# A change to a kernel

A Trainium2 kernel in Tile. Each change is traced through the code before it is run; then its result is given, and at the end why.

## The inputs

From the reference program:

~~~python
D_MODEL = 1024
BATCH = 1
SEQ = 256
DEPTH = 2
N_EVEN = (DEPTH + 1) // 2
N_ODD = DEPTH // 2
D_A = D_MODEL // 2
D_B = D_MODEL // 2
CONV_A = 31
CONV_B = 3
D_IN_EVEN = 2 * D_A + 3 * D_B
D_RNN = D_MODEL
RNN_BLOCK = 256
RNN_HEADS = D_RNN // RNN_BLOCK
CONV_C = 4
LRU_C = 8.0
N_EXPERTS = 16
N_EXPERT_GROUPS = 4
EXPERTS_PER_GROUP = N_EXPERTS // N_EXPERT_GROUPS
TOP_K = 2
D_EXPERT = D_MODEL
MOE_BLOCK = 128
LN_EPS = 1e-5
ALPHA = (2.0 * DEPTH) ** 0.25
BETA = (8.0 * DEPTH) ** -0.25
HEAD_DIM = 64
A_HEADS = 4
IDX_HEADS = 8
IDX_DIM = 64
DSA_TOPK_MAX = 256
DSA_IDX_SCALE = (IDX_HEADS ** -0.5) * (IDX_DIM ** -0.5)
B_HEADS = 4
MOBA_BLOCK = 256
MOBA_TOPK = 3
MOBA_Q_CHUNK = 64
C_HEADS = 8
Q_BLOCK = 128
D_FF = 2816
ROPE_THETA = 10000.0
RMS_EPS = 1e-6
A_WIDTH = A_HEADS * HEAD_DIM
B_WIDTH = B_HEADS * HEAD_DIM
C_WIDTH = C_HEADS * HEAD_DIM
MIX_WIDTH = A_WIDTH + B_WIDTH + C_WIDTH
IN_WIDTH = sum(IN_SIZES)
_drawn_inputs = setup_inputs
def setup_inputs(seed=0):
    out = dict(first_inputs(seed))
    for name, value in second_inputs(seed + 1).items():
        if name != "x":
            out[name + "_2"] = value
    return out
def setup_inputs(seed=0):
    import zlib
    import numpy as np
    out = dict(_drawn_inputs(seed))
    spreads = {}
    factors = {'even_a_ln_g': 2.682,
     'even_a_ln_b': 2.754,
     'odd_b_gate_a': 7.209,
     'odd_b_gate_x': 6.414,
     'a_q_norm_2': 6.952,
     'a_k_norm_2': 7.623,
     'b_q_norm_2': 7.714,
     'b_k_norm_2': 7.604,
     'c_q_norm_2': 6.119,
     'c_k_norm_2': 6.311}
    for name, (base, spread) in spreads.items():
        noise = np.random.default_rng([zlib.crc32(name.encode()), seed]).standard_normal(out[name].shape)
        drawn = base * np.exp(spread * noise) if base else spread * noise
        out[name] = __import__('jax').numpy.asarray(drawn.astype(out[name].dtype))
    for name, factor in factors.items():
        out[name] = (out[name] * factor).astype(out[name].dtype)
    return out
~~~

## The kernel

This version passes the check below. Parts that the changes do not touch are left out, as marked.

~~~python
from contextlib import ExitStack
import numpy as np
import concourse.bass as bass
import concourse.tile as tile
from concourse import mybir
F32 = mybir.dt.float32
F32R = mybir.dt.float32r
BF = mybir.dt.bfloat16
I32 = mybir.dt.int32
AF = mybir.ActivationFunctionType
OP = mybir.AluOpType
AX = mybir.AxisListType
PSUM = bass.MemoryType.PSUM
D = 1024
S = 256
KC = 8
D_FF = 2816
class Stream:
    def __init__(self, k):
        self.k, self.items, self.pools, self.free = k, [], {}, {}
        self.loaded, self.used, self.tiles, self.held, self.n = 0, 0, {}, [], 0
# ... lines 22 to 24 left out
    def add(self, items, where, extra=(), name=None):
# ... lines 26 to 31 left out
    def fill(self):
        while self.loaded < len(self.items):
            key, shape, parts, where = self.items[self.loaded]
# ... lines 35 to 57 left out
def cols(ap, c0, n, h=None):
# ... lines 59 to 77 left out
def rows(ap, r0, n):
    return ap[r0:r0 + n, :].rearrange("(c p) e -> p c e", p=128)
def split(k, w):
    nc = k.nc
    a, b = w.shape[1], w.shape[2]
    h, l = [k.split.tile([128, 1024], F32R, name=n)[:, :a * b].rearrange("p (a b) -> p a b", a=a) for n in ("wh", "wl")]
    with k.tc.high_priority(offset=k.prio):
        nc.scalar.activation(h, w, AF.Copy)
        nc.vector.tensor_tensor(l, w, h.bitcast(F32), OP.subtract)
# ... lines 87 to 92 left out
def transpose_half(k, src, xh, xl, tt, g):
    nc = k.nc
    p = k.ps.tile([128, 4, 128], F32, name="pB", bufs=4)
    for i in range(4):
        nc.tensor.transpose(p[:, i, :], src[:, i * 128:(i + 1) * 128], k.ident)
    h = xh[:, g * 4:g * 4 + 4, tt * 128:(tt + 1) * 128]
    l = xl[:, g * 4:g * 4 + 4, tt * 128:(tt + 1) * 128]
    nc.scalar.activation(h, p, AF.Copy)
    nc.vector.tensor_tensor(l, p, h.bitcast(F32), OP.subtract)
def rms_xT(k, x, gb):
    with k.tc.high_priority(offset=BPRIO):
        return rms_xT_(k, x, gb)
def rms_xT_(k, x, gb):
    nc = k.nc
    xh = k.act.tile([128, KC, S], F32R, name="xh")
    xl = k.act.tile([128, KC, S], F32R, name="xl")
    for tt in range(2):
        sq = [k.two.tile([128, 512], F32, name="sq", bufs=2) for _ in range(2)]
        ss = k.two.tile([128, 4], F32, name="ss", bufs=2)
# ... lines 112 to 115 left out
        nc.vector.tensor_scalar(ss[:, 2:3], ss[:, 2:3], 1.0 / D, 1e-6, OP.mult, OP.add)
        nc.gpsimd.tensor_tensor(ss[:, 3:4], ss[:, 2:3], k.mhalf, OP.pow)
        for g in range(2):
            e = slice(g * 512, (g + 1) * 512)
            nc.vector.scalar_tensor_tensor(sq[g], x[:, tt, e], ss[:, 3:4], gb[:, e], OP.mult, OP.mult)
# ... lines 121 to 133 left out
def stationary(k, key, xh, xl, nf, tag="pB"):
    P = [k.ps.tile([128, 2, S], F32, name=tag, bufs=4) for _ in range((nf + 1) // 2)]
    st = min(4, 1024 // (nf * 128))
    for half in range(2):
        v = k.ws.get(key + (half,))
        for c0 in range(0, 4, st):
            h, l = split(k, v[:, c0:c0 + st, :])
            for i in range(st):
                c = half * 4 + c0 + i
                for f in range(nf):
                    mm3(k, P[f // 2][:, f % 2, :], h[:, i, f * 128:(f + 1) * 128],
                        l[:, i, f * 128:(f + 1) * 128], xh[:, c, :], xl[:, c, :],
                        c == 0 and f % 2 == 0, c == KC - 1, skip_group_check=True)
        k.ws.done()
    return P
def ffn(k, tag, x, gb):
    with k.tc.tile_pool(name="ffn" + tag, bufs=2) as pool:
        return ffn_(k, tag, x, gb, pool)
def ffn_(k, tag, x, gb, pool):
    nc = k.nc
    k.prio = PRIOS["f"]
    xh, xl = rms_xT(k, x, gb)
    ng = 6
    nf = lambda g: 4 if g < 5 else 2
    Y = [[k.ps.tile([128, 512], F32, name="pA", bufs=4) for _ in range(2)] for _ in range(2)]
    H = {}
    def mm(g, f, tt, n, w, last=False):
# ... lines 161 to 174 left out
    def down_last():
        T = []
        for g in (ng - 2, ng - 1):
            for i in range(nf(g) // 2):
                v = k.ws.get((tag, "d", g, i))
                T += [(g, 2 * i + f, split(k, v[:, f:f + 1, :])) for f in range(2)]
        for tt in range(2):
            for n in range(2):
                for j, (g, f, w) in enumerate(T):
                    mm(g, f, tt, n, w, j == len(T) - 1)
# ... lines 185 to 187 left out
        for _ in range(len(T) // 2):
            k.ws.done()
    for g in range(ng):
        G = stationary(k, (tag, "g", g), xh, xl, nf(g))
# ... lines 192 to 196 left out
        for i in range(nf(g) // 2):
# ... lines 198 to 200 left out
            nc.scalar.activation(hh[:, 2 * i:2 * i + 2], s, AF.Copy)
            nc.vector.tensor_tensor(hl[:, 2 * i:2 * i + 2], s, hh[:, 2 * i:2 * i + 2].bitcast(F32),
                                    OP.subtract)
        H[g] = (hh, hl)
    down_last()
# ... lines 206 to 219 stand in the diff
    k.nc.sync.dma_start(b, k.rows_d[r:r + 1, :n].to_broadcast([128, n]))
    return b
H_W = [
    ("iq", [(384, 512)]),
# ... lines 224 to 238 left out
def moving(k, key, xh, xl, n):
    P = [k.ps.tile([128, 512], F32, name="pA", bufs=4) for _ in range(2)]
    for half in range(2):
        v = k.ws.get(key + (half,))
        for c0 in range(0, 4, 2):
            h, l = split(k, v[:, c0:c0 + 2, :])
            for i in range(2):
                c = half * 4 + c0 + i
                for tt in range(2):
                    t = slice(tt * 128, (tt + 1) * 128)
                    mm3(k, P[tt][:, :n], xh[:, c, t], xl[:, c, t], h[:, i, :], l[:, i, :], c == 0, c == KC - 1)
# ... lines 250 to 274 left out
def rope(k, pool, src, H, C, Sn, out, tmpn="rp"):
    nc = k.nc
    b = pool.tile([128, 8, 64], F32, name=tmpn, bufs=1)[:, :H]
    bc = lambda t: t[:, None, :].to_broadcast([128, H, t.shape[1]])
# ... lines 279 to 282 left out
def head_rstd(k, pool, src, H, rs, scl=None):
# ... lines 284 to 288 left out
    nc.gpsimd.tensor_tensor(rs, rs, k.mhalf[:, 0:1].to_broadcast([128, H]), OP.pow)
def heads_T(k, src, dst, tt):
    nc = k.nc
    H = src.shape[1]
    p = k.ps.tile([128, 4, 128], F32, name="pB", bufs=4)
    for j in range(H // 2):
        nc.tensor.transpose(p[:, j, :], src[:, 2 * j:2 * j + 2, :], k.ident)
    nc.scalar.activation(dst[:, :, tt * 128:(tt + 1) * 128], p[:, :H // 2], AF.Copy)
def qk(k, qT, kT, j0, qt, shared, nb=None):
    nc = k.nc
    n = (qt + 1) * 128
    P = [k.ps.tile([128, 2, S], F32, name="pB", bufs=4) for _ in range(2)]
    for j in range(2):
        for s in range(2):
            r = slice(64 * s, 64 * s + 64)
            o = P[s][:, j, :n]
            nc.tensor.matmul(o, qT[r, j0 + j, qt * 128:(qt + 1) * 128],
                             kT[r, 0 if shared else j0 + j, :n], start=j == 0, stop=nb is None,
                             skip_group_check=True)
    if nb is not None:
        for j in range(2):
            for s in range(2):
                h = 2 * (j0 + j) + s
                nc.tensor.matmul(P[s][:, j, :n], k.ident[:8, h:h + 1].to_broadcast([8, 128]), nb[:, :n],
                                 start=False, stop=True, skip_group_check=True)
    return P
def softmax_pv(k, pool, P, qt, masks, scl, V, O, j0, shared):
# ... lines 316 to 332 left out
    for kt in range(qt + 1):
        pp = k.ps.tile([128, 4, 128], F32, name="pB", bufs=4)
        for h in range(4):
            nc.tensor.transpose(pp[:, h, :], sm[:, h, kt * 128:(kt + 1) * 128], k.ident)
        nc.scalar.activation(pt[:, kt], pp, AF.Copy)
    for j in range(2):
        for kt in range(qt + 1):
            for s in range(2):
                h = 2 * j + s
                v = V[:, kt, 0 if shared else 2 * (j0 + j) + s, :]
                nc.tensor.matmul(O[j0 + j][64 * s:64 * s + 64, qt * 128:(qt + 1) * 128], v, pt[:, kt, h, :],
                                 start=kt == 0, stop=kt == qt, skip_group_check=True)
def hybrid(k, tag, x, gb, prm, cs):
    nc, tc = k.nc, k.tc
    with tc.tile_pool(name="hyb" + tag, bufs=1) as pool:
        def new(shape, name, dt=F32, bufs=1):
            return pool.tile(shape, dt, name=name, bufs=bufs)
# ... lines 350 to 363 left out
        for tt in range(2):
# ... lines 365 to 375 left out
        for tt in range(2):
# ... lines 377 to 398 left out
        pc = k.ps.tile([128, 512], F32, name="pB", bufs=4)
        nc.tensor.matmul(pc[:8, :S], lf[:, 0], k.upto, start=True, stop=False, skip_group_check=True)
        nc.tensor.matmul(pc[:8, 128:S], lf[:, 1], k.upto[:, :128], start=False, stop=True, skip_group_check=True)
        nck = new([8, S], "nck")
        nc.scalar.activation(nck, pc[:8, :S], AF.Copy, scale=-1.0)
        amask = new([128, 2, S], "amask")
        for qt in range(2):
# ... lines 406 to 429 left out
            nc.vector.tensor_scalar(am, wk[:, :n], -3.2e38, NEG, OP.is_gt, OP.mult)
            nc.vector.tensor_tensor(amask[:, qt, d], amask[:, qt, d], k.causal, OP.min)
        OH = new([128, 8, S], "oh", F32R)
        OL = new([128, 8, S], "ol", F32R)
        def out_split(c, o):
            nc.scalar.activation(OH[:, c], o, AF.Copy)
            nc.vector.tensor_tensor(OL[:, c], o, OH[:, c].bitcast(F32), OP.subtract)
        def attend(c0, qT, kT, j0, mask, scl, V, shared, nb=None, gate=None):
            po = k.ps.tile([128, 2, S], F32, name="pB", bufs=4)
# ... lines 439 to 452 left out
        T = {}
        for nm, gi in (("cq", 4), ("ck", 5)):
            P = moving(k, (tag, nm), xh, xl, 512)
            T[nm] = new([128, 4, S], "T4", bufs=2)
            for tt in range(2):
# ... lines 458 to 463 left out
                nc.vector.tensor_tensor(r, src, rs[:, :, None].to_broadcast([128, 8, 64]), OP.mult)
                nc.gpsimd.tensor_tensor(r, r, prm[:, None, gi * 64:gi * 64 + 64].to_broadcast([128, 8, 64]),
                                        OP.mult)
                heads_T(k, r, T[nm], tt)
        P = moving(k, (tag, "cv"), xh, xl, 512)
        cv = new([128, 2, 8, 64], "cv")
        for tt in range(2):
            nc.scalar.activation(cv[:, tt], hd(P[tt], 0, 8), AF.Copy)
        G = stationary(k, (tag, "cg"), xh, xl, 4, "pA")
# ... lines 473 to 476 left out
        for j0 in (0, 2):
            attend(4 + j0, T["cq"], T["ck"], j0, cm, None, cv, False, nck, [sg[:, j0], sg[:, j0 + 1]])
# ... lines 479 to 482 left out
        for tt in range(2):
# ... lines 484 to 489 left out
            nc.vector.tensor_tensor(r[:, 4:], r[:, 4:], rsb[:, tt, 4:, None].to_broadcast([128, 4, 64]), OP.mult)
# ... lines 491 to 494 left out
        for tt in range(2):
            nc.scalar.activation(bv[:, tt], hd(P[tt], 0, 4), AF.Copy)
# ... lines 497 to 500 left out
        out_proj(k, (tag, "o"), OUT_CH, OH, OL, 4, end)
    return x
ALPHA = 4.0 ** 0.25
NE = 16
CAP = 64
def layer_norm(k, z, gb, bb):
    with k.tc.high_priority(offset=BPRIO):
        return layer_norm_(k, z, gb, bb)
def layer_norm_(k, z, gb, bb):
    nc = k.nc
    for tt in range(2):
# ... lines 512 to 518 left out
        for g in range(2):
            y = z[:, tt, g * 512:(g + 1) * 512]
            e = slice(g * 512, (g + 1) * 512)
            nc.vector.scalar_tensor_tensor(y, y, mv[:, 0:1], gb[:, e], OP.subtract, OP.mult)
            nc.vector.scalar_tensor_tensor(y, y, mv[:, 3:4], bb[:, e], OP.mult, OP.add)
    return z
def moe_items(tag, w1, w3, w2):
    out = []
    for e in range(NE):
# ... lines 528 to 557 stand in the diff
                 (("lg", NE), ("pr", NE), ("sc", 8), ("sums", 24), ("gs", 11), ("gw", 11), ("gn", 4), ("g8", 8),
                  ("pm", NE + 6), ("wk", NE + 6), ("m8", 8), ("r8", 8), ("st", 12), ("mv", 6), ("c", NE))}
            for n, c0 in (("gs", 4), ("g8", 1), ("pm", NE), ("r8", 2)):
                v.memset(t[n][:, c0:], -5.0)
            self.T.append(t)
        self.M, self.G, self.POS = (k.one.tile([128, 2, NE], F32, name=n) for n in ("M", "G", "POS"))
        self.one = small(1, "one")
    def half(self, tt, n, rows):
# ... lines 566 to 568 left out
        t = self.T[tt]
        e = slice(n * 512, (n + 1) * 512)
        v.bn_stats(t["st"][:, n * 6:n * 6 + 6], z[:, tt, e])
        p = k.ps.tile([128, 4, 128], F32, name="pB", bufs=4)
        for i in range(4):
            nc.tensor.transpose(p[:, i, :], z[:, tt, (n * 4 + i) * 128:(n * 4 + i + 1) * 128], k.ident)
        nc.scalar.activation(self.xT[tt][:, n * 4:n * 4 + 4], p, AF.Copy)
        if n == 0 and tt == 0:
            self.pp = k.ps.tile([128, 5, NE], F32, name="pB", bufs=4)
        pl = self.pp[:, 3 + tt]
        for c in range(n * 4, n * 4 + 4):
            last = nc.tensor.matmul(pl, self.xT[tt][:, c], self.W[:, c], start=c == 0, stop=c == KC - 1,
                                    skip_group_check=True)
# ... lines 582 to 589 left out
        with k.tc.high_priority(offset=CPRIO):
# ... lines 591 to 593 left out
        zh, zl = self.zh, self.zl = [k.act.tile([128, 2, D], F32R, name=n) for n in ("xh", "xl")]
        for i in range(2):
            for g in range(2):
                e = slice(g * 512, (g + 1) * 512)
                y = z[:, i, e]
                m = self.T[i]["mv"]
                v.tensor_scalar(y, y, m[:, 0:1], m[:, 3:4], OP.subtract, OP.mult)
                with k.tc.issue_after(self.T[0]["exp"].ins), k.tc.issue_after(pow_.ins):
                    nc.scalar.activation(zh[:, i, e], y, AF.Copy)
                    nc.gpsimd.tensor_tensor(zl[:, i, e], y, zh[:, i, e].bitcast(F32), OP.subtract)
        with k.tc.high_priority(offset=CPRIO):
# ... lines 605 to 610 left out
        gb, bb = rows
        with k.tc.issue_after(last.ins):
            for i in range(2):
                for g in range(2):
                    e = slice(g * 512, (g + 1) * 512)
                    y = z[:, i, e]
                    v.scalar_tensor_tensor(y, y, ALPHA, gb[:, e], OP.mult, OP.mult)
                    v.scalar_tensor_tensor(y, bb[:, e], ALPHA, y, OP.mult, OP.add)
# ... lines 619 to 627 stand in the diff
        v = nc.vector
        t = self.T[tt]
        lg, pr, sc, sums, gs, gw, gn, g8, pm, wk, m8, r8, _, mv, c = list(t.values())[:15]
        q = lambda a: a.rearrange("p (g e) -> p g e", e=4)
# ... lines 632 to 646 left out
        v.tensor_scalar(gn, gw[:, 0:4], -9.0, -1.0, OP.is_equal, OP.add)
        v.tensor_tensor(q(pm[:, :NE]), gn[:, :, None].to_broadcast([128, 4, 4]), q(pr), OP.add)
        v.max(m8, pm[:, :NE])
        v.tensor_copy(r8[:, 0:2], m8[:, 0:2])
        v.match_replace(wk, r8, pm, -9.0)
        v.tensor_scalar(self.M[:, tt], wk[:, :NE], -9.0, None, OP.is_equal)
        v.tensor_tensor(sc[:, 6:7], m8[:, 0:1], m8[:, 1:2], OP.add)
        v.reciprocal(sc[:, 6:7], sc[:, 6:7])
        v.scalar_tensor_tensor(self.G[:, tt], pm[:, :NE], sc[:, 6:7], self.M[:, tt], OP.mult, OP.mult)
    def slots(self, tt):
        k = self.k
        nc = k.nc
# ... lines 659 to 666 stand in the diff
    for tt in range(2):
        nc.tensor.matmul(pp[:, 2], ones, M[:, tt], start=tt == 0, stop=tt == 1, skip_group_check=True)
    F = pool.tile([128, 3, NE], F32, name="F")
    cnt = pool.tile([128, NE], F32, name="cnt")
    nc.vector.tensor_copy(cnt, pp[:, 2])
    for i in range(3):
        nc.vector.tensor_scalar(F[:, i], cnt, float(CAP * (i + 1)), None, OP.is_gt)
    O = pool.tile([128, 3 * NE], F32, name="O")
    Ff = F.rearrange("p a b -> p (a b)")
    nc.vector.tensor_tensor_scan(O, k.upto[:, 128:128 + 3 * NE], Ff, 0.0, OP.mult, OP.add)
    nx = pool.tile([1, 1], I32, name="nx")
    nc.vector.tensor_copy(nx, O[0:1, 3 * NE - 1:])
    return Ff, O, nx
def gather(k, route, oh, n, out):
    xth, xtl = route.zh, route.zl
    gain, bias = (k.cp[c][:, route.l] for c in ("ln1_g", "ln1_b"))
    nc = k.nc
    per = 512 // n
    P = [k.ps.tile([128, per, n], F32, name="pA", bufs=4) for _ in range(KC // per)]
    for tt in range(2):
        for c in range(KC):
            o = P[c // per][:, c % per]
            f = slice(c * 128, (c + 1) * 128)
            nc.tensor.matmul(o, xth[:, tt, f], oh[tt], start=c % per == 0 and tt == 0, stop=False,
                             skip_group_check=True)
            nc.tensor.matmul(o, xtl[:, tt, f], oh[tt], start=False, stop=tt == 1, skip_group_check=True)
    for c in range(KC):
        nc.scalar.activation(out[:, c], P[c // per][:, c % per], AF.Identity, scale=gain[:, c:c + 1],
                             bias=bias[:, c:c + 1])
def expert(k, pool, xg, pos, gate, acc, get, done):
    nc = k.nc
    pst = k.ps.tile([128, S], F32, name="pB", bufs=4)
    for tt in range(2):
        nc.tensor.transpose(pst[:, tt * 128:(tt + 1) * 128], pos[tt].to_broadcast([128, 128]), k.ident)
    st = pool.tile([128, S], F32, name="st", bufs=1)
    nc.vector.tensor_scalar(st, pst, k.slot, None, OP.is_equal)
    Hs = {}
    for nm in "13":
        h = Hs[nm] = k.ps.tile([128, 512], F32, name="pB", bufs=4)
        for i in range(4):
            v = get(nm, i)
            for q in range(2):
                c = 2 * i + q
                for j in range(2):
                    nc.tensor.matmul(h[64 * j:64 * j + 64], xg[:, c], v[:, q, j * 512:(j + 1) * 512],
                                     start=c == 0, stop=c == KC - 1, skip_group_check=True)
            done()
    hb = pool.tile([128, 512], F32, name="hb", bufs=1)
    nc.scalar.activation(hb, Hs["1"], AF.Silu)
    nc.vector.tensor_tensor(hb, hb, Hs["3"], OP.mult)
    pt = k.ps.tile([128, 4, 128], F32, name="pB", bufs=4)
    for i in range(4):
        nc.tensor.transpose(pt[:, i], hb[:, i * 128:(i + 1) * 128], k.ident)
    hT = pool.tile([128, 4, 2, 64], F32, name="hT", bufs=1)
    nc.scalar.activation(hT.rearrange("p a b c -> p a (b c)"), pt, AF.Copy)
    y = k.ps.tile([128, 512], F32, name="pB", bufs=4)
    for i in range(4):
        v = get("2", i)
        for q in range(2):
            f = 2 * i + q
            for j in range(2):
# ... lines 728 to 734 stand in the diff
        for j in range(2):
            r = slice(64 * j, 64 * j + 64)
            nc.tensor.matmul(po[j], st[r, tt * 128:(tt + 1) * 128], ys[r], start=True, stop=True)
        for j in range(2):
            e = slice(j * 512, (j + 1) * 512)
            nc.vector.scalar_tensor_tensor(acc[:, tt, e], po[j], gate[tt], acc[:, tt, e], OP.mult, OP.add)
def moe(k, tag, x, route, rows, w1, w3, w2, ov_at=5):
    nc, tc = k.nc, k.tc
    with ExitStack() as ctx, ExitStack() as ctx_c:
        pool = ctx.enter_context(tc.tile_pool(name="moe" + tag, bufs=1, reuse_waits="tile"))
        ring_c = ctx_c.enter_context(tc.tile_pool(name="ringC" + tag, bufs=NC, side="right", reuse_waits="tile"))
        k.ws.pool("C", ring_c, NC)
        xgp = [pool]
        M, G, POS, pp = route.M, route.G, route.POS, route.pp
        acc = x
        def pick(e):
# ... lines 751 to 758 stand in the diff
        F, O, nx = overflow_blocks(k, pool, M, pp)
        def overflow(pool):
            n = nc.values_load(nx[0:1, 0:1], min_val=0, max_val=7)
            ctr = pool.tile([128, 1], F32, name="ctr")
            nc.vector.memset(ctr, 1.0)
            with tc.If(n > 0):
                with tc.For_i(0, n):
                    t = lambda nm, sh: pool.tile(sh, F32, name="v" + nm, bufs=1)
                    sel, b48, e16 = t("sel", [128, 48]), t("b48", [128, 48]), t("e16", [128, NE])
                    sc = t("sc", [128, 8])
                    nc.vector.scalar_tensor_tensor(sel, O, ctr, F, OP.is_equal, OP.mult)
# ... lines 770 to 778 left out
                    p16 = t("p16", [128, 2, NE])
                    oh = pool.tile([128, 2, CAP], F32R, name="voh")
                    for tt in range(2):
                        nc.vector.tensor_tensor(p16[:, tt], POS[:, tt], e16, OP.mult)
                        nc.vector.tensor_reduce(sc[:, 2 + tt:3 + tt], p16[:, tt], AX.X, OP.add)
                        nc.vector.tensor_tensor(sc[:, 2 + tt:3 + tt], sc[:, 2 + tt:3 + tt], sc[:, 1:2], OP.subtract)
                        nc.vector.tensor_tensor(p16[:, tt], G[:, tt], e16, OP.mult)
                        nc.vector.tensor_reduce(sc[:, 4 + tt:5 + tt], p16[:, tt], AX.X, OP.add)
                        nc.vector.tensor_tensor(oh[:, tt], k.iota64, sc[:, 2 + tt:3 + tt].to_broadcast([128, CAP]),
                                                OP.is_equal)
                    xg = pool.tile([128, KC, CAP], F32, name="vxg")
                    gather(k, route, [oh[:, 0], oh[:, 1]], CAP, xg)
                    er = nc.sync.value_load(ei[0:1, 0:1], min_val=0, max_val=NE - 1)
                    def get(nm, i):
                        src = {"1": w1, "3": w3, "2": w2}[nm]
                        v = pool.tile([128, 2, D], F32, name="vw", bufs=1)
# ... lines 795 to 797 left out
                    expert(k, pool, xg, [sc[:, 2:3], sc[:, 3:4]], [sc[:, 4:5], sc[:, 5:6]], acc, get,
                           lambda: None)
        for e in range(NE):
            if e == 2:
                k.ws.free["C"] = 0
# ... lines 803 to 816 stand in the diff
def even_items(tag, w_in, w_out):
    out = []
    for nm, c in (("av", 0), ("ag", 512), ("bc", 1536), ("bx", 2048), ("bb", 1024)):
        out += col_items((tag, nm), w_in, [(c, 512)])
# ... lines 821 to 830 left out
def x_T(k, x):
    xh = k.act.tile([128, KC, S], F32R, name="xh")
    xl = k.act.tile([128, KC, S], F32R, name="xl")
    with k.tc.high_priority(offset=BPRIO):
        for tt in range(2):
# ... lines 836 to 838 left out
def out_proj(k, key, order, hh, hl, tail, end):
    Y = [[k.ps.tile([128, 512], F32, name="pA", bufs=4) for _ in range(2)] for _ in range(2)]
# ... lines 841 to 852 left out
    T = []
    for i in range(8 - tail, 8, 2):
        v = k.ws.get(key + (i // 2,))
        T += [(i + q, split(k, v[:, q:q + 1, :])) for q in range(2)]
    for tt in range(2):
        for n in range(2):
            for i, w in T:
# ... lines 860 to 864 left out
def mix_out(k, key, order, hh, hl, x, l, pool, rows, xT):
    r = Route(k, pool, x, l, xT)
    def end(tt, n, y):
        e = slice(n * 512, (n + 1) * 512)
        k.nc.vector.scalar_tensor_tensor(x[:, tt, e], x[:, tt, e], ALPHA, y, OP.mult, OP.add)
        r.half(tt, n, rows)
    k.nc.scalar.activation(r.one, hh[:, order[-1], 0:1].bitcast(F32), AF.Exp, scale=0.0)
    out_proj(k, key, order, hh, hl, TAIL, end)
    return r
def even_mixer(k, tag, x, xt, rows, cp, pool):
    nc, tc = k.nc, k.tc
    with tc.tile_pool(name="split" + tag, bufs=SB) as k.split:
        k.prio = PRIOS["e"]
        xh = k.act.tile([128, KC, S], F32R, name="xh")
        xl = k.act.tile([128, KC, S], F32R, name="xl")
        with tc.high_priority(offset=BPRIO):
            for c in range(0, KC, 2):
                h = xh[:, c:c + 2]
                nc.scalar.activation(h, xt[:, c:c + 2], AF.Copy)
                nc.vector.tensor_tensor(xl[:, c:c + 2], xt[:, c:c + 2], h.bitcast(F32), OP.subtract)
# ... lines 885 to 889 left out
        for j in range(NDG):
            nc.gpsimd.tensor_scalar(dg[:, j], k.ident, cp["a_dw"][:, 2, j:j + 1], None, OP.mult)
# ... lines 892 to 901 left out
        for j in range(31):
            for c in range(2):
                if c and j >= ND1:
                    continue
                w = cp["a_dw"][:, c, j:j + 1]
                if j == 0:
                    nc.vector.tensor_scalar(a[:, c], ap[:, c, j:j + S], w, cp["a_b"][:, c:c + 1], OP.mult, OP.add)
                else:
                    nc.vector.scalar_tensor_tensor(a[:, c], ap[:, c, j:j + S], w, a[:, c], OP.mult, OP.add)
        def tap(c, j):
            t = pool.tile([128, S], F32, name="tap", bufs=3)
            nc.scalar.activation(t, ap[:, c, j:j + S], AF.Copy, scale=cp["a_dw"][:, c, j:j + 1])
            nc.gpsimd.tensor_tensor(a[:, c], a[:, c], t, OP.add)
# ... lines 915 to 921 stand in the diff
        nc.scalar.activation(a[:, 2], pc, AF.Identity, bias=cp["a_b"][:, 2:3])
        for j in range(NDG, 31):
            tap(2, j)
        for j in range(ND1, 31):
            tap(1, j)
        C = stationary(k, (tag, "bc"), xh, xl, 4, "pA")
        for i in range(2):
            nc.scalar.activation(bc[:, 2 * i:2 * i + 2], C[i], AF.Copy)
# ... lines 930 to 932 left out
        for c in range(4):
            for j in range(3):
                w = cp["b_dw"][:, c, j:j + 1]
# ... lines 936 to 939 left out
        B = stationary(k, (tag, "bb"), xh, xl, 4, "pA")
        rows = [load_row(k, pool.tile([128, D], F32, name=n), r) for n, r in zip(("ap", "bp"), rows)]
        hh = k.act.tile([128, KC, S], F32R, name="xh")
        hl = k.act.tile([128, KC, S], F32R, name="xl")
        for i in range(2):
            s = slice(2 * i, 2 * i + 2)
            o = slice(4 + 2 * i, 6 + 2 * i)
            nc.vector.tensor_tensor(bc[:, s], B[i], bc[:, s], OP.mult)
            nc.scalar.activation(hh[:, o], bc[:, s], AF.Copy)
            nc.vector.tensor_tensor(hl[:, o], bc[:, s], hh[:, o].bitcast(F32), OP.subtract)
        pm = k.ps.tile([128, S], F32, name="pB", bufs=4)
        for c in range(4):
            nc.tensor.matmul(pm, mean512, a[:, c], start=c == 0, stop=c == 3)
        for c in range(4):
            nc.vector.tensor_tensor(a[:, c], a[:, c], pm, OP.subtract)
        pv = k.ps.tile([128, 8], F32, name="pB", bufs=4)
# ... lines 956 to 961 left out
        for tt in range(2):
            for c in range(4):
                nc.tensor.matmul(pv[:, tt:tt + 1], sq[c][:, tt * 128:(tt + 1) * 128], mean512[:, 0:1],
                                 start=c == 0, stop=c == 3, skip_group_check=True)
        rs = pool.tile([128, 2], F32, name="rs")
        nc.vector.tensor_scalar(rs, pv[:, 0:2], 1e-5, None, OP.add)
        nc.gpsimd.tensor_tensor(rs, rs, k.mhalf.to_broadcast([128, 2]), OP.pow)
        pr = k.ps.tile([128, S], F32, name="pB", bufs=4)
        for tt in range(2):
            nc.tensor.transpose(pr[:, tt * 128:(tt + 1) * 128], rs[:, tt:tt + 1].to_broadcast([128, 128]), k.ident)
        for c in range(4):
            nc.vector.tensor_tensor(a[:, c], a[:, c], pr, OP.mult)
            nc.scalar.activation(a[:, c], a[:, c], AF.Silu, scale=cp["a_g"][:, c:c + 1], bias=cp["a_lb"][:, c:c + 1])
            nc.scalar.activation(hh[:, c], a[:, c], AF.Copy)
            nc.vector.tensor_tensor(hl[:, c], a[:, c], hh[:, c].bitcast(F32), OP.subtract)
        xT = pool.tile([128, 2, KC, 128], F32, name="a")
        return mix_out(k, (tag, "o"), [4, 5, 6, 7, 0, 1, 2, 3], hh, hl, x, 0, pool, rows, [xT[:, 0], xT[:, 1]])
def odd_mixer(k, tag, x, rows, cp):
    nc, tc = k.nc, k.tc
    with tc.tile_pool(name="odd" + tag, bufs=1) as pool, tc.tile_pool(name="split" + tag, bufs=SB) as k.split:
        k.prio = PRIOS["o"]
        xh, xl = x_T(k, x)
        xr = pool.tile([128, KC, S], F32, name="xr")
        gate = {nm: pool.tile([128, KC, S], F32, name=nm) for nm in ("ga", "gx")}
        xp = pool.tile([128, KC, 3 + S], F32, name="xp")
        nc.gpsimd.memset(xp[:, :, :3], 0.0)
        sp = pool.tile([128, 8], F32, name="sp")
        l1 = log1p_exp_neg_abs(k, pool, cp["lam"], 8)
        nc.vector.tensor_scalar(sp, cp["lam"], -1.0, 0.0, OP.mult, OP.max)
# ... lines 991 to 994 left out
        for t in (2, 3):
            U = stationary(k, (tag, t), xh, xl, 4)
            for c in range((t - 2) * 4, (t - 2) * 4 + 4):
                u = U[c % 4 // 2][:, c % 2]
                nc.scalar.activation(xp[:, c, 3:], u, AF.Copy)
                nc.scalar.activation(xr[:, c], u, AF.Identity, scale=cp["c_dw"][:, c, 3:4], bias=cp["c_b"][:, c:c + 1])
                for j in (2, 1, 0):
                    nc.vector.scalar_tensor_tensor(xr[:, c], xp[:, c, j:j + S], cp["c_dw"][:, c, j:j + 1], xr[:, c],
                                                   OP.mult, OP.add)
        for nm, b in (("ga", cp["g_a"]), ("gx", cp["g_x"])):
            g = gate[nm]
            v = k.ws.get((tag, nm))
            for h in range(4):
                p = k.ps.tile([128, 2, S], F32, name="pB", bufs=4)
                for j in range(2):
                    for i in range(2):
                        nc.tensor.matmul(p[:, j], v[:, 2 * h + i, j * 128:(j + 1) * 128], xr[:, 2 * h + i],
                                         start=i == 0 and j == 0, stop=i == 1, skip_group_check=True)
# ... lines 1013 to 1017 left out
        th = pool.tile([128, KC, 3 + S], F32, name="xp")[:, :, :S]
        with k.tc.high_priority(offset=OPRIO):
            for c in range(0, KC, 2):
# ... lines 1021 to 1027 left out
            for c in range(0, KC, 2):
# ... lines 1029 to 1033 left out
        hh = pool.tile([128, KC, S], F32R, name="ga")
        hl = pool.tile([128, KC, S], F32R, name="gx")
        for t in (0, 1):
            U = stationary(k, (tag, t), xh, xl, 4)
            for i in range(2):
# ... lines 1039 to 1042 left out
                nc.scalar.activation(hh[:, s], g, AF.Copy)
                nc.vector.tensor_tensor(hl[:, s], g, hh[:, s].bitcast(F32), OP.subtract)
        gb = pool.tile([128, 2, D], F32, name="xp")
        rows = [load_row(k, gb[:, i], r) for i, r in enumerate(rows)]
        xT = pool.tile([128, 2, KC, 128], F32, name="xr")
        return mix_out(k, (tag, "o"), list(range(8)), hh, hl, x, 1, pool, rows, [xT[:, 0], xT[:, 1]])
def warm(k, n):
    p = k.ps.tile([128, 128], F32, name="pB", bufs=4)
    ones = k.upto[:, 128:]
    for i in range(n):
        k.nc.tensor.matmul(p, ones, ones, start=True, stop=True)
def consts(k, pool):
    nc = k.nc
    jp = pool.tile([128, 128], I32, name="ap")
    nc.gpsimd.iota(jp, pattern=[[1, 128]], base=0, channel_multiplier=-1)
    def new(name, n, pool=k.const):
        t = pool.tile([128, n], F32, name=name)
        setattr(k, name, t)
        return t
    def ramp(t, pattern, base, cm=0):
        nc.gpsimd.iota(t, pattern=pattern, base=base, channel_multiplier=cm, allow_small_or_imprecise_dtypes=True)
    nc.vector.memset(new("upto", 256)[:, 128:], 1.0)
# ... lines 1065 to 1071 stand in the diff
    for j in range(2):
        ramp(k.slot[64 * j:64 * j + 64], [[0, 1]], 1, 1)
    ramp(new("ecode", 48, k.one).rearrange("p (a b) -> p a b", b=NE), [[0, 3], [1, NE]], 0)
    ramp(new("bcode", 48, k.one).rearrange("p (a b) -> p a b", b=NE), [[CAP, 3], [0, NE]], CAP)
def masks(k):
    v = k.nc.vector
    jp = k.two.tile([128, 128], I32, name="jp")
    k.nc.gpsimd.iota(jp, pattern=[[1, 128]], base=0, channel_multiplier=-1)
    k.causal01, k.causal2, k.later = (k.two.tile([128, n], F32, name=nm)
                                      for nm, n in (("causal01", 128), ("causal2", 256), ("later", 128)))
    v.tensor_scalar(k.causal01, jp, 0.0, None, OP.is_le)
    v.memset(k.causal2[:, :128], 0.0)
    k.causal = k.causal2[:, 128:]
    v.tensor_scalar(k.causal, jp, 0.0, NEG, OP.is_gt, OP.mult)
    v.tensor_scalar(k.later, jp, 0.0, -3e38, OP.is_gt, OP.mult)
# ... lines 1087 to 1096 stand in the diff
XL = ["gpsimd", "gpsimd", "vector", "vector"]
NDG = 16
SB = 3
NWARM = 10
NWARM2 = 9
ND1 = 25
# ... lines 1103 to 1108 stand in the diff
    nc = k.nc = tc.nc
    k.tc = tc
    with ExitStack() as ctx:
        def pool(name, bufs=1, **kw):
            return ctx.enter_context(tc.tile_pool(name=name, bufs=bufs, **kw))
        k.const = pool("const")
        k.act = pool("act")
# ... lines 1116 to 1122 stand in the diff
        for name, sh in COLS:
            n = int(np.prod(sh))
# ... lines 1125 to 1131 stand in the diff
        ws.add(first, one)
        ws.add(moe_items("m0", d["moe_w1"][0], d["moe_w3"][0], d["moe_w2"][0]), one, EXTRA, "C")
        ws.add(odd_items("o", d["odd_w_in"][0], d["odd_w_gate_a"][0], d["odd_w_gate_x"][0], d["odd_w_out"][0]), one)
        ws.add(moe_items("m1", d["moe_w1"][1], d["moe_w3"][1], d["moe_w2"][1]), one, EXTRA, "C")
        for l in range(2):
            ws.add(ffn_items(f"f{l}", d["ffn1_w_gate_2"][l], d["ffn1_w_up_2"][l], d["ffn1_w_down_2"][l]), "A")
            ws.add(hyb_items(f"h{l}", d["w_in_2"][l], d["w_out_2"][l]), "A")
            ws.add(ffn_items(f"g{l}", d["ffn2_w_gate_2"][l], d["ffn2_w_up_2"][l], d["ffn2_w_down_2"][l]), "A")
        with tc.tile_pool(name="one", bufs=1) as k.one, tc.tile_pool(name="ringB", bufs=NB) as ringB:
            ws.pools["B"], ws.free["B"] = ringB, NB
# ... lines 1142 to 1147 stand in the diff
                for c in range(4):
                    if c % 2 == 0:
# ... lines 1150 to 1156 stand in the diff
            with tc.high_priority():
                consts(k, ep)
            for l in range(2):
                ln1 = R_LN1 + l, R_LN1 + 2 + l
                if l == 0:
                    with even:
                        r = even_mixer(k, "e", x, xt, ln1, cp, ep)
                else:
                    r = odd_mixer(k, "o", x, ln1, cp)
                x = moe(k, f"m{l}", x, r, (R_LN2 + l, R_LN2 + 2 + l), d["moe_w1"][l], d["moe_w3"][l], d["moe_w2"][l])
        k.two = pool("two")
        k.split = pool("split2", SB2)
        def gain(r, get=load_row):
# ... lines 1170 to 1175 stand in the diff
            x = ffn(k, f"f{l}", x, gs.pop(0))
            gs.append(gain(R_F2 + l))
            x = hybrid(k, f"h{l}", x, gs.pop(0), prm, cs)
            if l == 0:
                gs.append(gain(R_F1 + 1))
            x = ffn(k, f"g{l}", x, gs.pop(0))
        ov = out.rearrange("o (t p) d -> p (o t) d", p=128)
        for tt in range(2):
            nc.scalar.dma_start(ov[:, tt], x[:, tt])
_BIG = ["x", "xt", "even_w_in", "even_w_out", "odd_w_in", "odd_w_gate_a", "odd_w_gate_x", "odd_w_out",
        "moe_w1", "moe_w3", "moe_w2", "ffn1_w_gate_2", "ffn1_w_up_2", "ffn1_w_down_2", "w_in_2", "w_out_2",
        "ffn2_w_gate_2", "ffn2_w_up_2", "ffn2_w_down_2"]
# ... lines 1188 to 1195 stand in the diff
    tap = lambda w: w.T.reshape(-1, 128, w.shape[0]).transpose(1, 0, 2).reshape(128, -1)
    inv = (np.float32(1) / np.float32(10000) ** (np.arange(0, 64, 2, dtype=np.float32) / np.float32(64)))
    ang = np.arange(S, dtype=np.float32)[:, None] * inv.astype(np.float32)[None]
    c, s = np.cos(ang), np.sin(ang)
    cs = np.stack([np.concatenate([c, c], 1), np.concatenate([-s, s], 1)], 1)
    cs = cs.reshape(2, 128, 2, 64).transpose(1, 0, 2, 3).reshape(128, -1)
    cols_ = np.concatenate([
        tap(i["even_a_dw"][0]), col(i["even_a_dw_b"][0]), col(i["even_a_ln_g"][0]), col(i["even_a_ln_b"][0]),
        tap(i["even_b_dw"][0]), tap(i["odd_c_dw"][0]), col(i["odd_c_dw_b"][0]), col(i["odd_b_gate_a"][0]),
# ... lines 1205 to 1220 stand in the diff
    nc = _bacc.Bacc("TRN2", target_bir_lowering=False, num_devices=1)
    ins = {f"in_{n}": a for n, a in arrays(inputs).items()}
    d = {n[3:]: nc.dram_tensor(n, a.shape, mybir.dt.from_np(a.dtype), kind="ExternalInput").ap()
         for n, a in ins.items()}
    out = nc.dram_tensor("out_0", (1, S, D), F32, kind="ExternalOutput").ap()
# ... lines 1226 to 1229 left out
~~~

## The check

Each version is built for the chip and then run in the instruction-level simulator with its race detector on. The run must end, and the outputs must be finite and agree with the reference within bounds. A version can fail by a data race, a semaphore race, a deadlock, NaN or inf, wrong values, a read of memory that it has not written, or a refusal by the build. The simulator fills memory that was never written with NaN and refuses most reads of bytes that still belong to an earlier tile. Tile gives a tile its slot at its first write; tiles of one tag take their slots in the order in which the code first writes them, while other ready work may be reordered; a deadlock over slots is found when the kernel is built.

## Change 1, to the kernel above

~~~diff
--- before.py
+++ after.py
@@ -206,14 +206,13 @@
     return x
 def bcast_row(k, b, r):
     nc = k.nc
-    n = b.shape[1]
     nr = k.rows.shape[0]
-    for i in range((n + 511) // 512):
-        m = min(512, n - 512 * i)
-        p = k.ps.tile([128, 512], F32, name="pB", bufs=4)
-        nc.tensor.matmul(p[:, :m], k.ident[:nr, 2 * r + i:2 * r + i + 1].to_broadcast([nr, 128]), k.rows[:, :m],
-                         start=True, stop=True)
-        nc.scalar.activation(b[:, 512 * i:512 * i + m], p[:, :m], AF.Copy)
+    for h in range(2):
+        p = k.ps.tile([128, 4, 128], F32, name="pB", bufs=4)
+        for i in range(4):
+            j = 8 * r + 4 * h + i
+            nc.tensor.matmul(p[:, i], k.ident[:nr, j:j + 1].to_broadcast([nr, 128]), k.rows, start=True, stop=True)
+        nc.scalar.activation(b[:, 512 * h:512 * h + 512], p, AF.Copy)
     return b
 def load_row(k, b, r):
     n = b.shape[1]
@@ -528,30 +527,31 @@
         for nm, w in (("1", w1), ("3", w3), ("2", w2)):
             out += row_items((tag, e, nm), w[e], list(range(8)))
     return out
-def route_consts(k):
+def route_consts(k, pool):
     nc = k.nc
     v = nc.vector
-    W = k.route_w = k.one.tile([128, KC, 2, 2, NE], F32, name="route_w")
+    W = k.route_w = k.one.tile([128, KC, 2, NE], F32, name="route_w")
+    B = pool.tile([128, KC, 2, NE], F32, name="route_b")
     k.route_c = k.one.tile([128, 2, NE], F32, name="route_c")
-    for i, n in enumerate(("ln1_g", "ln1_b")):
+    wr = k.wr.rearrange("p (c e) -> p c e", e=NE)
+    p = k.ps.tile([128, 2, 2, NE], F32, name="pB", bufs=4)
+    for i, (n, T) in enumerate((("ln1_g", W), ("ln1_b", B))):
         for l in range(2):
-            v.tensor_tensor(W[:, :, i, l], k.cp["wr"], k.cp[n][:, l, :, None].to_broadcast([128, KC, NE]), OP.mult)
-    br = k.cp["br"]
-    p = k.ps.tile([128, 2, 2, NE], F32, name="pB", bufs=4)
-    for c in range(KC):
-        nc.tensor.matmul(p, k.upto[:, 128:], W[:, c], start=c == 0, stop=c == KC - 1)
-    mean = k.one.tile([128, 2, NE], F32, name="route_m")
+            v.tensor_tensor(T[:, :, l], wr, k.cp[n][:, l, :, None].to_broadcast([128, KC, NE]), OP.mult)
+        for c in range(KC):
+            nc.tensor.matmul(p[:, i], k.upto[:, 128:], T[:, c], start=c == 0, stop=c == KC - 1)
+    mean = pool.tile([128, 2, NE], F32, name="route_m")
     v.tensor_scalar(mean, p[:, 0], 1.0 / D, None, OP.mult)
     for l in range(2):
-        v.tensor_tensor(W[:, :, 0, l], W[:, :, 0, l], mean[:, None, l].to_broadcast([128, KC, NE]), OP.subtract)
-        v.tensor_tensor(k.route_c[:, l], p[:, 1, l], br, OP.add)
+        v.tensor_tensor(W[:, :, l], W[:, :, l], mean[:, None, l].to_broadcast([128, KC, NE]), OP.subtract)
+        v.tensor_tensor(k.route_c[:, l], p[:, 1, l], k.cp["br"], OP.add)
 class Route:
     def __init__(self, k, pool, z, l, xT):
         nc = k.nc
         v = nc.vector
         self.k, self.z, self.l, self.xT = k, z, l, xT
         small = lambda w, n: pool.tile([128, w], F32, name=n)
-        self.W, self.c = k.route_w[:, :, 0, l], k.route_c[:, l]
+        self.W, self.c = k.route_w[:, :, l], k.route_c[:, l]
         self.T = []
         for tt in range(2):
             t = {n: small(w, f"{n}{tt}") for n, w in
@@ -619,9 +619,9 @@
     def pick(self, tt, e):
         k = self.k
         if tt == 0:
-            self.OH = k.one.tile([128, 2, 4, CAP], F32R, name="OH")
-        return k.nc.vector.tensor_tensor(self.OH[:, tt], k.iota64[:, None, :].to_broadcast([128, 4, CAP]),
-                                         self.POS[:, tt, e:e + 4, None].to_broadcast([128, 4, CAP]), OP.is_equal)
+            self.OH = k.one.tile([128, 2, PK, CAP], F32R, name="OH")
+        return k.nc.vector.tensor_tensor(self.OH[:, tt], k.iota64[:, None, :].to_broadcast([128, PK, CAP]),
+                                         self.POS[:, tt, e:e + PK, None].to_broadcast([128, PK, CAP]), OP.is_equal)
     def choose(self, tt, pl):
         k = self.k
         nc = k.nc
@@ -659,8 +659,8 @@
         pp = self.pp
         if tt:
             nc.tensor.matmul(pp[:, 1], k.upto[:, 128:], self.M[:, 0], start=True, stop=False, skip_group_check=True)
-        nc.tensor.matmul(pp[:, tt], k.before, self.M[:, tt], start=not tt, stop=True, skip_group_check=True)
-        nc.vector.scalar_tensor_tensor(self.POS[:, tt], pp[:, tt], 1.0, self.M[:, tt], OP.add, OP.mult)
+        nc.tensor.matmul(pp[:, tt], k.upto[:, :128], self.M[:, tt], start=not tt, stop=True, skip_group_check=True)
+        nc.vector.tensor_tensor(self.POS[:, tt], pp[:, tt], self.M[:, tt], OP.mult)
 def overflow_blocks(k, pool, M, pp):
     nc = k.nc
     ones = k.upto[:, 128:]
@@ -728,7 +728,7 @@
                 nc.tensor.matmul(y[64 * j:64 * j + 64], hT[:, f % 4, f // 4], v[:, q, j * 512:(j + 1) * 512],
                                  start=f == 0, stop=f == KC - 1, skip_group_check=True)
         done()
-    ys = pool.tile([128, 512], F32, name="ys", bufs=1)
+    ys = pool.tile([128, 512], F32, name="hb", bufs=1)
     nc.scalar.activation(ys, y, AF.Copy)
     for tt in range(2):
         po = [k.ps.tile([128, 512], F32, name="pA", bufs=4) for _ in range(2)]
@@ -751,8 +751,8 @@
             if e:
                 for tt in range(2):
                     route.pick(tt, e)
-            xg = xgp[e // 4 % 2].tile([128, KC, 4 * CAP], F32, name="xg")
-            gather(k, route, [route.OH[:, tt].rearrange("p a b -> p (a b)") for tt in range(2)], 4 * CAP, xg)
+            xg = xgp[e // PK % 2].tile([128, KC, PK * CAP], F32, name="xg")
+            gather(k, route, [route.OH[:, tt].rearrange("p a b -> p (a b)") for tt in range(2)], PK * CAP, xg)
             return xg
         with k.tc.high_priority(offset=BPRIO):
             xg = pick(0)
@@ -803,14 +803,14 @@
                 ctx_c.close()
                 vp = ctx.enter_context(tc.tile_pool(name="over" + tag, bufs=1, reuse_waits="tile"))
                 xgp.append(vp)
-            if e and e % 4 == 0:
+            if e and e % PK == 0:
                 xg = pick(e)
             if e == ov_at:
                 overflow(vp)
             if e == NE - 3:
                 gb = pool.tile([128, KC, 4 * CAP], F32, name="xg").rearrange("p a b -> p (a b)")
                 rows = [bcast_row(k, gb[:, i * D:(i + 1) * D], r) for i, r in enumerate(rows)]
-            expert(k, pool, xg[:, :, (e % 4) * CAP:(e % 4 + 1) * CAP],
+            expert(k, pool, xg[:, :, (e % PK) * CAP:(e % PK + 1) * CAP],
                    [POS[:, tt, e:e + 1] for tt in range(2)], [G[:, tt, e:e + 1] for tt in range(2)], acc,
                    lambda nm, i, e=e: k.ws.get((tag, e, nm, i)), k.ws.done)
         return layer_norm(k, acc, *rows)
@@ -915,7 +915,7 @@
         nc.scalar.activation(a[:, 3], ap[:, 3, 0:S], AF.Identity, scale=cp["a_dw"][:, 3, 0:1], bias=cp["a_b"][:, 3:4])
         for j in range(1, 31):
             tap(3, j)
-        route_consts(k)
+        route_consts(k, pool)
         pc = k.ps.tile([128, S], F32, name="pB", bufs=4)
         for j in range(NDG):
             nc.tensor.matmul(pc, dg[:, j], ap[:, 2, j:j + S], start=j == 0, stop=j == NDG - 1)
@@ -1065,7 +1065,6 @@
     nc.vector.tensor_scalar(new("ident", 128), jp, 0.0, None, OP.is_equal)
     nc.vector.memset(new("mhalf", 1), -0.5)
     warm(k, NWARM)
-    nc.vector.tensor_scalar(new("before", 128, k.one), jp, 0.0, None, OP.is_gt)
     nc.vector.tensor_scalar(k.upto[:, :128], jp, 0.0, None, OP.is_ge)
     ramp(new("iota64", CAP, k.one), [[1, CAP]], 1)
     new("slot", 1, k.one)
@@ -1087,10 +1086,11 @@
 COLS = [("a_dw", (4, 31)), ("a_b", (4,)), ("a_g", (4,)), ("a_lb", (4,)), ("b_dw", (4, 3)),
         ("c_dw", (8, 4)), ("c_b", (8,)), ("g_a", (8,)), ("g_x", (8,)), ("lam", (8,)),
         ("ln1_g", (2, 8)), ("ln1_b", (2, 8)), ("br", (NE,)),
-        ("wr", (8, NE)), ("cs", (4, 64))]
+        ]
 NCOLS = sum(int(np.prod(s)) for _, s in COLS)
-R_LN1, R_LN2, R_F1, R_MIX, R_F2, R_PRM, NROWS = 0, 4, 8, 10, 12, 14, 16
-NA, NB, NC = 7, 7, 5
+R_LN2, R_F1, R_LN1, R_MIX, R_F2, R_PRM, NROWS = 0, 4, 6, 10, 12, 14, 16
+NPE = 5
+NA, NB, NC = 7, 7, 6
 EXTRA = range(NA + NB, NA + NB + NC)
 PRIOS = dict(e=400, o=400, f=60, h=60)
 TAIL = 6
@@ -1103,6 +1103,7 @@
 SB2 = 3
 OPRIO = 0
 BPRIO = 1000
+PK = 2
 CPRIO = 2000
 def build(tc, d, out):
     k = K()
@@ -1116,7 +1117,7 @@
         k.ps = pool("ps", 4, space=PSUM)
         ringA = pool("ringA", NA)
         x = k.act.tile([128, 2, D], F32, name="x")
-        k.rows = k.const.tile([2 * NROWS, D // 2], F32, name="rows")
+        k.rows = k.const.tile([8 * NPE, D // 8], F32, name="rows")
         k.rows_d = d["rows"]
         ct = k.const.tile([128, NCOLS], F32, name="ct")
         cp, o = {}, 0
@@ -1125,7 +1126,6 @@
             cp[name] = ct[:, o:o + n] if len(sh) == 1 else ct[:, o:o + n].rearrange("p (a b) -> p a b", a=sh[0])
             o += n
         k.cp = cp
-        cs = ct[:, NCOLS - 256:].rearrange("p (t c d) -> p t c d", t=2, c=2)
         ws = k.ws = Stream(k)
         one = ["A", "B"]
         first = even_items("e", d["even_w_in"][0], d["even_w_out"][0])
@@ -1142,6 +1142,7 @@
             even = ExitStack()
             ep = even.enter_context(tc.tile_pool(name="even", bufs=1))
             xt = ep.tile([128, KC, S], F32, name="a")
+            k.wr = ep.tile([128, KC * NE], F32, name="wr")
             for i in range(2):
                 key, shape, [(dst, src)], where = ws.items[i]
                 p = []
@@ -1150,7 +1151,8 @@
                         p.append((xt[:, 4 * i + c:4 * i + c + 2], rows(d["xt"], 512 * i + c * 128, 256)))
                     p.append(((slice(c, c + 1),) + dst[1:], src[:, c:c + 1]))
                 if i:
-                    p += [(ct, d["cols"]), (k.rows, d["rows"].rearrange("r (h n) -> (r h) n", h=2))]
+                    p += [(ct, d["cols"]), (k.rows, d["rows"][:NPE].rearrange("r (h n) -> (r h) n", h=8)),
+                          (k.wr, d["wr"])]
                 ws.items[i] = (key, shape, p, where)
             ws.pool("A", ringA, NA)
             nc.sync.dma_start(x, d["x"].rearrange("o (t p) d -> p (o t) d", p=128))
@@ -1170,6 +1172,8 @@
             return get(k, k.two.tile([128, D], F32, name="gain", bufs=2), r)
         gs = [gain(R_F1, bcast_row)]
         masks(k)
+        cs = k.two.tile([128, 2, 2, 64], F32, name="cs")
+        nc.sync.dma_start(cs.rearrange("p t c d -> p (t c d)"), d["cs"])
         for l in range(2):
             gs.append(gain(R_MIX + l))
             prm = load_row(k, k.two.tile([128, 392], F32, name="prm", bufs=1), R_PRM + l)
@@ -1188,8 +1192,7 @@
 def arrays(i):
     a = {n: np.ascontiguousarray(i[n]) for n in _BIG if n != "xt"}
     a["xt"] = np.ascontiguousarray(np.asarray(i["x"])[0].T)
-    a["cols"], a["rows"] = layout(i)
-    return a
+    return a | layout(i)
 def layout(i):
     i = {n: np.asarray(v, dtype=np.asarray(v).dtype) for n, v in i.items() if n not in _BIG}
     col = lambda v: np.ascontiguousarray(v).reshape(-1, 128).T
@@ -1205,16 +1208,17 @@
         col(i["odd_b_gate_x"][0]), col(i["odd_lam"][0]),
         *[col(i[n][l]) for n in ("ln1_g", "ln1_b") for l in range(2)],
         np.broadcast_to(i["b_router"], (128, NE)),
-        i["w_router"].reshape(8, 128, NE).transpose(1, 0, 2).reshape(128, -1), cs.astype(np.float32)], 1)
+        ], 1)
+    wr = i["w_router"].reshape(8, 128, NE).transpose(1, 0, 2).reshape(128, -1)
     rows_ = np.zeros((NROWS, D), np.float32)
-    rows_[0:2], rows_[2:4] = i["ln1_g"], i["ln1_b"]
-    rows_[4:6], rows_[6:8] = i["ln2_g"], i["ln2_b"]
-    rows_[8:10], rows_[10:12], rows_[12:14] = i["ffn1_norm_2"], i["mix_norm_2"], i["ffn2_norm_2"]
+    for r, n in ((R_LN2, "ln2_g"), (R_LN2 + 2, "ln2_b"), (R_F1, "ffn1_norm_2"), (R_LN1, "ln1_g"),
+                 (R_LN1 + 2, "ln1_b"), (R_MIX, "mix_norm_2"), (R_F2, "ffn2_norm_2")):
+        rows_[r:r + 2] = i[n]
     for l in range(2):
         for j, n in enumerate(("a_q", "a_k", "b_q", "b_k", "c_q", "c_k")):
-            rows_[14 + l, 64 * j:64 * j + 64] = i[n + "_norm_2"][l]
-        rows_[14 + l, 384:392] = i["forget_bias_2"][l]
-    return np.ascontiguousarray(cols_), rows_
+            rows_[R_PRM + l, 64 * j:64 * j + 64] = i[n + "_norm_2"][l]
+        rows_[R_PRM + l, 384:392] = i["forget_bias_2"][l]
+    return {"cols": np.ascontiguousarray(cols_), "rows": rows_, "wr": np.ascontiguousarray(wr), "cs": cs.astype(np.float32)}
 def kernel(**inputs):
     import concourse.bacc as _bacc
     from concourse.bass_utils import run_bass_kernel_spmd as _run
~~~

### Trace

1. The hunks, in order.
- `bcast_row`: two PSUM tiles `pB` [128,4,128] (one 2 KiB bank each), four matmuls per tile over `k.rows` (now [40,128]), one ACT copy of 512 columns per tile.
- `route_consts(k, pool)`: `route_w` shrinks to [128,8,2,16]; `route_b` and `route_m` go to the `even` pool; matmuls go per half `p[:, i]`.
- `Route`: `self.W = k.route_w[:, :, l]`.
- `pick`: `OH` [128,2,PK,CAP] with PK = 2.
- `slots`: `k.before` becomes `k.upto[:, :128]`; the +1 is dropped.
- `expert`: `ys` takes tag `hb`, bufs=1.
- `moe`: picks every 2 experts; `xg` is [128,8,128].
- Call site; `before` removed; `COLS` loses `wr` and `cs`; row numbers permuted; NC 5 to 6.
- `build`: `k.rows` [40,128], `k.wr` in `ep`, `cs` in `k.two`, loads, `layout`.

2. `bcast_row` indices. `rows` is [16,1024]; `d["rows"][:NPE]` is rows 0..4, and "r (h n) -> (r h) n" with h=8 gives [40,128]. Row r, chunk c lies at partition 8r+c. `j = 8 * r + 4 * h + i` runs over 8r..8r+7, matching. Callers: `gain(R_F1, bcast_row)` has r=4, giving j 32..39, within 40. In `moe`, `(R_LN2 + l, R_LN2 + 2 + l)` gives r in {0,2} and {1,3}, maximum j=31. All are within the five rows. `load_row` takes R_LN1=6.., R_MIX, R_F2, R_PRM from `k.rows_d`, the whole DRAM tensor, and R_F1+1=5: `gs.append(gain(R_F1 + 1))` uses the default `load_row`. Closed.

3. Operands of that matmul. The stationary is `k.ident[:40, j:j+1]` broadcast to [40,128], and the moving is `k.rows` [40,128]; output p[:, i] is [128,128]. A contraction of 40 starting at partition 0 is legal in shape. Each uses `start=True, stop=True` in the same bank. The Trainium skill says first_mm clears the bits but not the data over the bank; each group is one matmul, so nothing accumulates later and earlier data stay. Could the group check object to a second start in the bank? Each group is closed by `stop=True`, and the `transpose` calls fill quarters of a bank one after another in the same way. The copy takes p as [128,4,128] into `b[:, 512*h:...]` [128,512]: shapes differ in rank. Existing lines include `nc.scalar.activation(hb, ...)` with equal ranks, and `hT.rearrange("p a b c -> p a (b c)"), pt`, rearranged to match. Does activation accept unequal rank with equal element counts?

4. Rank evidence. In `softmax_pv`, `nc.scalar.activation(pt[:, kt], pp, AF.Copy)` has an unseen `pt` shape, though `pt[:, kt, h, :]` makes it rank 3. In the even mixer, `nc.vector.tensor_tensor(bc[:, s], B[i], bc[:, s], ...)` matches rank. In `gather`, `out[:, c]` is rank 2 and so is P. In `heads_T`, `nc.tensor.transpose(p[:, j, :], src[:, 2*j:2*j+2, :], k.ident)` passes [128,2,64] as an input to a rank-2 output, on TensorE. In old `route_consts`, `nc.tensor.matmul(p, k.upto[:, 128:], W[:, c], ...)` is rank 4 to 4. `transpose_half`: `h` and `p` are both rank 3. Whether ACT needs equal ranks is not shown by a printed line; per partition both are 512 contiguous elements, so the data moved is right. The Trainium skill does not say anything about rank. This remains a small build risk.

5. `route_consts`. T[:, :, l] is [128,8,16]; `wr` is `k.wr` viewed (c e), [128,8,16]. For i=0, W and eight matmuls into p[:,0] [128,2,16], start at c==0, stop at c==7. Then i=1, into p[:,1], same bank, start at c=0 clearing bits of the bank. p[:,0]'s group has finished by then in code order. May Tile reorder the two groups? If the second group's start fell between c of the first, the first would overwrite partial sums. The Tile page states that same-bank pairs of two TensorE instructions within a tensor get queue order, and both write the one tile p. The bank tracker therefore keeps their program order. Mean reads p[:,0], bias p[:,1]; data survive the bit clear. The mean is over D of wr*g, subtracted from W: same formula. B carries wr*b, its sum p[:,1] is the constant. Same values as before, in [128,2,16] form.

6. W rewritten in place: `v.tensor_tensor(W[:, :, l], W[:, :, l], mean...)` follows the matmul reads via Tile's WAR. `Route` reads `k.route_w[:, :, l]` as [128,8,16], `self.W[:, c]` [128,16]. Closed.

7. Lifetimes. `k.wr` lives in `ep`, and `even` closes after the even mixer (`with even:`). Its only printed reads are in `route_consts`, called inside `even_mixer`. `k.wr` is loaded in the i=1 parts with `(k.wr, d["wr"])`, dst an AP/tile [128,128], src [128,128]; the sibling `(ct, d["cols"])` has the same form. Are the parts' destinations tested against the tile by `fill`? Those lines are left out, but `k.rows` and `ct` pass identically. `d["wr"]` exists since `arrays` returns `a | layout(i)`, and `build` takes every array as input. Line 1220-1225 uses dtype of numpy arrays; `cs.astype(np.float32)` is contiguous enough after the transpose/reshape copy; `rows_` is fresh. float32 `wr` follows the input dtype.

8. `cs`. `k.two.tile([128,2,2,64])` is written by a sync DMA before the loop; `d["cs"]` is [128,256]. `cs.rearrange("p t c d -> p (t c d)")` matches. Layout builds (p, tt, c, 64): `cs.reshape(2,128,2,64).transpose(1,0,2,3)`. Identical order. `k.two` has bufs=1 with name `cs` used once here. Does `layout`'s local `cs` keep the name `s`? unaffected.

9. `cols`. Removing wr and cs from COLS and the trailing concatenation keeps the earlier order; `br` is last in both. NCOLS follows COLS. Other users of `k.cp["wr"]`: only the replaced one in print.

10. Slots. Old `before` = (jp > 0), jp = column − partition, so strictly earlier tokens; +1 then times M. New `upto[:, :128]` = (jp ≥ 0) counts the token itself, so for M=1 inclusive = exclusive+1, and for M=0 the product is 0. tt=1: pp[:,1] = ones·M0 with start, then upto·M1 added. Equal to the old value. The counts in `overflow_blocks` use pp[:,2] with ones only. Does any other reader want pp[:,tt]? None is printed. Start flags: pp bank also holds finished groups, `start=not tt` unchanged.
`upto` is a k.const tile written before use; the second half is memset. `warm` uses only k.upto[:,128:].
`tensor_tensor` with pp in PSUM and M in SBUF: one PSUM input. Legal.

11. `ys` sharing `hb`. `hb` is bufs=1; its last read is the four transposes into `pt`. `ys` is first written by `activation(ys, y)` after y's matmuls, which need hT, which needs pt. So `hb` can be released before `ys` gets the slot, and the next expert's `hb` waits for the `po` matmuls reading `ys[r]`. No cycle: those matmuls need `st` and pA only. In overflow the pool is vp with the same order; pools named per-object, tags `hb` same shape.

12. Picks with PK=2. `pick(0)` precedes; route.pick(tt,0) presumably occurs in Route, left out. `OH` bufs=1: gather(e) reads it before the next pick writes. xg for e=0: xgp[0]; e=2: index 1 — is `xgp` length 2 then? At e==2 the code block `if e == 2:` closes ring C, creates `vp` and appends, before `if e and e % PK == 0: xg = pick(e)`. So xgp[1] exists. Was ring C done by e==2? `k.ws.free["C"] = 0` at e==2 precedes, lines 803 on partly left out. With NC 6, `EXTRA = range(14, 20)`: items per expert are 3×4 = 12, so items 14..19 fall in expert 1, which ends at 23. They are consumed before e=2. Old 14..18 likewise.

13. `xg` slot sizes. Pool's tag `xg` is [128,8,128] (4 KiB) at e=0,4,8,12; at e==13 `gb = pool.tile([128, KC, 4 * CAP])` is 8 KiB. The slot takes the maximum, 8 KiB, as before. Alternation: e=12 uses index 0, pool, xg for experts 12,13. At e==13 gb is tagged `xg` in `pool`, the same single slot. Its first write is `bcast_row`'s ACT copy, which must wait for the release of e=12's `xg`.

14. Does that deadlock? The release of e=12's xg needs all its readers, including expert 13's `nc.tensor.matmul(h..., xg[:, c], ...)`, which the code issues after `bcast_row`. In the old kernel at e=13, xg from e=12 was in index 12//4%2 = 1, vp, so pool's slot (e=8..11) was free. Now index is 12//2%2 = 6%2 = 0: `pool`. So gb's write waits on expert 13's matmuls. Are these ordered behind gb on a queue? `bcast_row` first writes a `pB` PSUM tile with matmuls, then ACT copies into b. Tile gives slots at first write and may reorder; the gb write sits blocked. Expert 13 first-writes `pst` and h tiles in `pB`, bufs=4.

15. Count pB demand. `rows = [bcast_row ... for 2 rows]` makes 4 pB tiles (h=0,1 for two rows), all before expert 13's tiles in tag order. Each is released by its ACT copy into gb. The four fill all four pB slots. Expert 13's `pst` and h then need a pB slot, which frees only after a gb copy, which needs gb's slot, which needs expert 13's h matmuls reading `xg`. Tiles of one tag are first written in code order, so expert 13's tiles cannot overtake. This is a cycle. Even were only one p tile ahead, the next would be blocked, since the copies never start.

16. Is gb's slot really the one of e=12? e=12: `e % 2 == 0`, `xg = pick(12)`, `xgp[6 % 2] = xgp[0] = pool`. At e=13, `e % PK` is 1, no new pick, so `expert` reads `xg[:, :, 64:128]` of that tile after gb's allocation. The pool has bufs=1. `reuse_waits="tile"` leaves the slot count at one. Confirmed.

17. The finding ranks first on every schedule: in the first moe layer the scheduler finds no runnable instruction and the build reports a slot deadlock. The ACT rank question of step 4 would be a refusal, but nothing printed supports it. The forecast is a deadlock over the `xg` slot and the four pB slots.

Verdict before the run: it deadlocks (chance of passing: 4 in 100).

### Result

The version deadlocked.

~~~text
DeadlockException: Deadlock detected!
Tile xg_3349 (needed by I-3355, InstActivation from kernel.py::215) is waiting for a slot of tag 'xg' (without tag= or offset=, a tile's tag is its name) of pool 'moem0' (bufs=1); all of that tag's slots are held by xg_3202.
Tile pB_3374 (needed by I-3375, InstMatmult from kernel.py::700) is waiting for a slot of tag 'pB' (without tag= or offset=, a tile's tag is its name) of pool 'ps' (bufs=4); all of that tag's slots are held by pB_3350, pB_3356, pB_3362, pB_3368.
Tile wA_3384 (needed by I-3385, InstDMACopy from kernel.py::44) is waiting for a slot of tag 'wA' (without tag= or offset=, a tile's tag is its name) of pool 'ringA' (bufs=7); all of that tag's slots are held by wA_3177, wA_3255, wA_3267, wA_3280, wA_3292, wA_3315, wA_3327.
Tile wB_3390 (needed by I-3391, InstDMACopy from kernel.py::44) is waiting for a slot of tag 'wB' (without tag= or offset=, a tile's tag is its name) of pool 'ringB' (bufs=7); all of that tag's slots are held by wB_3183, wB_3261, wB_3273, wB_3286, wB_3298, wB_3321, wB_3333.
If the tiles on a line above must be live at the same time, raise bufs= for their tag or give some of them another tag.
  line 1230, in kernel: with tile.TileContext(nc) as tc:
~~~

## Trying a fix

Steps 13 to 16 found this. `xg_3349` is `gb` in `moem0`, and the holder `xg_3202` is the tile of `pick(12)`; the four held `pB` tiles are those of `bcast_row`. `gb` has to come after expert 13 in code order, once the last pick has gone to `vp`.

~~~diff
--- before.py
+++ after.py
@@ -808,5 +808,5 @@
             if e == ov_at:
                 overflow(vp)
-            if e == NE - 3:
+            if e == NE - PK:
                 gb = pool.tile([128, KC, 4 * CAP], F32, name="xg").rearrange("p a b -> p (a b)")
                 rows = [bcast_row(k, gb[:, i * D:(i + 1) * D], r) for i, r in enumerate(rows)]
~~~

At e = 14 `pick(14)` takes `xgp[1]`, `vp`, so `gb` takes the slot in `pool` that expert 13, already emitted, releases. Its four `pB` tiles then block nothing they wait for, and no later pick wants that slot. Tile sizes and pools stay the same, so the space total does not move. The remaining risk is a second fault behind the deadlock: the second layer, or a wrong value in the moved tables. Chance of passing: 89 in 100.

The patched version passed the check.

The run confirms that requesting `gb` after expert 13, the last reader of the tile in its slot, removes the deadlock, in both layers; the last pick from `pool`, `pick(12)`, came before `gb` in the failing version too. The patched version was not run on a chip. The patch cures the fault for the check. "`gb` has to come after expert 13" holds only while it shares that one slot and its waiting copies hold all four `pB` slots: a tag of its own in `vp` is another place, untested for space.

## Why change 1 failed

Tile writes tiles of one tag first in code order, so a tile that waits for a slot must not stand, with enough tiles of another tag, ahead of the slot's last reader. Before the change, `12 // 4 % 2` = 1 put the tile of experts 12 to 15 in `vp`, so the slot in `pool` belonged to experts 8 to 11, already issued.

On a chip. The build stops while the instructions are being ordered, so no program exists and nothing reaches a chip.

The trace in hindsight. The forecast of a deadlock was right, and steps 13 to 16 decided it.

Step 15's "Even were only one p tile ahead, the next would be blocked" is false: with one tile stuck, three of four `pB` slots would remain, enough for `pst` and the two `h` tiles of expert 13. The actual four do block it.

Step 17 holds: the build reports a deadlock over slots, and the pool it names, `moem0`, is that of the first moe layer.

Step 12's "lines 803 on partly left out" is false: lines 803 to 816 stand in the diff, with `ctx_c.close()` first. Step 5's "The bank tracker therefore keeps their program order" holds: two TensorE accesses to one bank within a tensor get queue order, which is all that step needs. The doubt of step 4 about ranks is settled by the patched version, which keeps `p` of rank 3 in the copy to a rank 2 slice.

To carry over. When a change alters how often a tile alternates between two pools, recompute which pool holds the live tile at every other request for that tag. Then, for each tag whose slots the live tile's last reader still needs, count the tiles issued ahead of that reader that cannot be released before the waiting tile gets its slot.
